# A change to a kernel

A Trainium2 kernel in raw Bass. Each change is traced through the code before it is run; then its result is given, and at the end why.

## The inputs

From the reference program:

~~~python
D_MODEL = 1024
BATCH = 1
SEQ = 512
DEPTH = 2
N_GROUPS = 4
MIX_WIDTH = D_MODEL
GROUP_WIDTH = MIX_WIDTH // N_GROUPS
HEAD_DIM = 64
GROUP_HEADS = GROUP_WIDTH // HEAD_DIM
Q_BLOCK = 128
MLA_Q_LORA = 192
MLA_KV_LORA = 128
MLA_NOPE_DIM = 64
MLA_ROPE_DIM = 32
MLA_V_DIM = HEAD_DIM
ROPE_THETA = 10000.0
IDX_HEADS = 4
IDX_DIM = 32
DSA_TOPK = 256
NSA_KV_DIM = HEAD_DIM
CMP_LEN = 32
CMP_STRIDE = 16
SEL_LEN = 64
SEL_TOPN = 16
WINDOW = 512
EPS = 1e-6
NEG_INF = -1e30
kernel_name = "hymba_mla_fox_dsa_nsa_adaln"
PROJ_WIDTH = sum(w for _, w in SEGMENTS)
_drawn_inputs = setup_inputs
def setup_inputs(seed: int = 0) -> dict:
    key = jax.random.key(seed)
    ks = jax.random.split(key, 20)
    f32 = jnp.float32
    nrm = lambda k, shape, s: jax.random.normal(k, shape, f32) * s
    D = D_MODEL
    return {
        "x": nrm(ks[0], (BATCH, SEQ, D), 1.0),
        "c": nrm(ks[1], (BATCH, D), 1.0),
        "rms_g": 1.0 + nrm(ks[2], (DEPTH, D), 0.05),
        "w_ada": nrm(ks[3], (DEPTH, D, 3 * D), 0.5 * D ** -0.5),
        "b_ada": nrm(ks[4], (DEPTH, 3 * D), 0.01),
        "w_in": nrm(ks[5], (DEPTH, D, PROJ_WIDTH), D ** -0.5),
        "mla_q_norm": 1.0 + nrm(ks[6], (DEPTH, MLA_Q_LORA), 0.05),
        "mla_w_uq": nrm(ks[7], (DEPTH, MLA_Q_LORA, GROUP_HEADS * (MLA_NOPE_DIM + MLA_ROPE_DIM)), MLA_Q_LORA ** -0.5),
        "mla_kv_norm": 1.0 + nrm(ks[8], (DEPTH, MLA_KV_LORA), 0.05),
        "mla_w_ukv": nrm(ks[9], (DEPTH, MLA_KV_LORA, GROUP_HEADS * (MLA_NOPE_DIM + MLA_V_DIM)), MLA_KV_LORA ** -0.5),
        "fox_b_f": 3.0 + nrm(ks[10], (DEPTH, GROUP_HEADS), 0.5),
        "nsa_cmp_pos": nrm(ks[11], (DEPTH, 2, CMP_LEN, NSA_KV_DIM), 0.1),
        "nsa_cmp_w1": nrm(ks[12], (DEPTH, 2, CMP_LEN * NSA_KV_DIM, NSA_KV_DIM), (CMP_LEN * NSA_KV_DIM) ** -0.5),
        "nsa_cmp_w2": nrm(ks[13], (DEPTH, 2, NSA_KV_DIM, NSA_KV_DIM), NSA_KV_DIM ** -0.5),
        "out_norm_g": 1.0 + nrm(ks[14], (DEPTH, MIX_WIDTH), 0.05),
        "w_out": nrm(ks[15], (DEPTH, MIX_WIDTH, D), MIX_WIDTH ** -0.5),
        "final_g": 1.0 + nrm(ks[16], (D,), 0.05),
    }
def setup_inputs(seed=0):
    import zlib
    import numpy as np
    out = dict(_drawn_inputs(seed))
    spreads = {}
    factors = {'b_ada': 2.789,
     'mla_q_norm': 8.0,
     'mla_kv_norm': 5.253,
     'fox_b_f': 11.797,
     'nsa_cmp_pos': 4.664,
     'out_norm_g': 3.214}
    for name, (base, spread) in spreads.items():
        noise = np.random.default_rng([zlib.crc32(name.encode()), seed]).standard_normal(out[name].shape)
        drawn = base * np.exp(spread * noise) if base else spread * noise
        out[name] = __import__('jax').numpy.asarray(drawn.astype(out[name].dtype))
    for name, factor in factors.items():
        out[name] = (out[name] * factor).astype(out[name].dtype)
    return out
~~~

## The kernel

This version passes the check below. Parts that the changes do not touch are left out, as marked.

~~~python
from contextlib import ExitStack
import numpy as np
import concourse.bass as bass
from concourse import mybir
F32 = mybir.dt.float32
BF16 = mybir.dt.bfloat16
ALU = mybir.AluOpType
ACT = mybir.ActivationFunctionType
AX_X = mybir.AxisListType.X
P = 128
D, SEQ, DEPTH = 1024, 512, 2
KD = D // P
NB = SEQ // P
H, HD = 4, 64
GW = H * HD
Q_LORA, KV_LORA, ROPE = 192, 128, 32
QK_W = HD + ROPE
# ... lines 18 to 20 left out
NCP = 32
# ... lines 22 to 31 left out
SPLIT_NAMES = list(SPLIT)
# ... lines 33 to 35 left out
RING = 3
N_GATE, N_SS = 4, 8
ADA_CHUNKS = 4
# ... lines 39 to 50 left out
UNITS = [(m, i, h) for m in MIXERS for i in range(NB) for h in range(H)]
NUN = len(UNITS)
OUT_COL = {"mla": 0, "fox": GW, "dsa": 2 * GW, "sel": 3 * GW, "win": 3 * GW}
FILLERS = SPLIT_NAMES[6:16]
PER_FILL = NUN // len(FILLERS)
CS_AT = 26
ADA_FROM = 44
CT_ORDER = [0, 1, 2, 3, 6, 7, 4, 5]
def main_items():
    items = []
    def split(c):
        return [("split", c, p) for p in range(PIECES)]
# ... lines 63 to 65 left out
    items += [("norm",)] + split(1) + [("first",)] + split(2)
    items += proj("A2") + split(3) + [("latr",)]
    items += proj("IQ") + split(4) + [("lat",)]
    items += proj("CM") + split(5) + [("blk",), ("uq",), ("ik",)]
    items += proj("FQ", 0) + [("ukv",), ("foxT",)] + proj("FQ", 1) + split(6) + [("idx", 1), ("hid",)]
    items += proj("FK", 0) + [("mq",), ("idx", 2)] + proj("FK", 1) + split(7) + [("mk",), ("kc",), ("idx", 3), ("fb",)]
    ada_chunks = (N_GATE + N_SS) * ADA_CHUNKS
    done_chunks = 0
    top = [(r, i) for r in range(TOPK // 8) for i in range(1, NB)]
    for t in range(NUN):
        items.append(("unit", t))
        name = FILLERS[t // PER_FILL]
        work = [(s, k) for s in steps_of(name) for k in range(KD)]
        n = t % PER_FILL
        mine = work[len(work) * n // PER_FILL:len(work) * (n + 1) // PER_FILL]
        for s in dict.fromkeys(s for s, _ in mine):
            ks = [k for q, k in mine if q == s]
            items.append(("proj", s, ks[0], ks[-1] + 1))
        c = SPLIT_NAMES.index(name) + 1
        if 1 <= n <= PIECES and t > PER_FILL:
            items.append(("split", c, n - 1))
        if t < len(top):
# ... lines 88 to 111 stand in the diff
    items += [("out", 6, 0, KD), ("x", 6), ("out", 7, 0, KD), ("x", 7), ("rms",)]
    return items
MAIN = main_items()
def ring_order():
    order = []
    for it in MAIN:
        if it[0] == "split" and it[2] == 0:
            order.append(("split", it[1]))
        elif it[0] in ("uq", "ukv"):
            order.append((it[0], 0))
        elif it[0] == "hid":
            order += [("cmpk", 0), ("cmpv", 0)]
        elif it[0] == "ada" and it[2] == 0:
            order.append(("ada", it[1]))
    return order
RING_UNITS = ring_order()
NR = len(RING_UNITS)
FIRST_UNITS = N_SS + 1
assert NR % RING == 0 and FIRST_UNITS % RING == 0
POS = {u: n for n, u in enumerate(RING_UNITS)}
def unit_width(u):
    kind, n = u
    if kind == "split":
# ... lines 135 to 139 left out
FIRST_W = N_SS * SLOT + KD * A1_W
# ... lines 141 to 148 left out
PR, PR_W = columns([("b_gate", KD), ("b_next", 2 * KD), ("rms_next", KD), ("out_g", KD), ("q_g", 2), ("kv_g", 1),
                    ("b_f", H), ("pos", 2 * CMP_J), ("w2k", 2 * HD), ("w2v", HD)])
P0, P0_W = columns([("b_first", 2 * KD), ("rms_first", KD), ("fin_g", KD), ("c", KD), ("mean", P), ("one", 1),
                    ("eps", 1), ("late", 1)])
CO, CO_W = columns([("ident", P), ("alibi", H * SEQ), ("mask", SEQ), ("cmpb", NB * H * NCP), ("cos", NB * 16),
                    ("sin", NB * 16), ("selrow", H * P), ("ones", SEQ)])
def program(nc, x_t, first, w_first, w_all, par, const, y_t):
    xs = nc.dram_tensor("xs", (P, KD, SEQ), F32).ap()
    with ExitStack() as ctx:
        def sb(name, shape, dt=F32):
            return ctx.enter_context(nc.sbuf_tensor(name, shape, dt))
        def sem(name):
            return ctx.enter_context(nc.semaphore(name))
        h_hi, h_lo = sb("h_hi", [P, KD, SEQ], F32R), sb("h_lo", [P, KD, SEQ], F32R)
        ring = sb("ring", [P, RING, SLOT])
        w_hi, w_lo = sb("w_hi", [P, 2, SLOT], F32R), sb("w_lo", [P, 2, SLOT], F32R)
        o_sb = sb("o_sb", [P, NB, D])
# ... lines 166 to 172 left out
        fb = sb("fb", [P, H, SEQ])
# ... lines 174 to 188 left out
        hidk, hidv = sb("hidk", [HD, NCP]), sb("hidv", [HD, H, NCP])
        kc2, vcd = sb("kc2", [P, NCP]), sb("vcd", [P, H, HD])
        pc = sb("pc", [P, NB, H, NCP])
        pct = sb("pct", [P, NB, P])
        cmx, cden, crec, cfac = (sb(n, [P, NB, H]) for n in ("cmx", "cden", "crec", "cfac"))
        nmx, rsum = sb("nmx", [P, NUN]), sb("rsum", [P, NUN])
        rinv, rfac = sb("rinv", [P, NUN]), sb("rfac", [P, NUN])
        otmp = sb("otmp", [P, GW])
        gss, gln, grs = (sb(n, [P, H, NB]) for n in ("gss", "gln", "grs"))
        pr_ = [sb(f"pr{n}", [P, SEQ]) for n in range(3)]
        pt = [sb(f"pt{n}", [P, SEQ]) for n in range(2)]
        ps = ctx.enter_context(nc.psum_tensor("ps", [P, 8, 512], F32))
        MISC = 1
        flat_o = o_sb[:, :, :].rearrange("p i d -> p (i d)")
        flat_s = sz[:, :, :].rearrange("p i d -> p (i d)")
        xT = flat_s.rearrange("p (k t) -> p k t", k=KD)
        xg = flat_o.rearrange("p (k t) -> p k t", k=KD)
# ... lines 206 to 221 left out
        rl = fb
        flat_fb = fb[:, :, :].rearrange("p h t -> p (h t)")
        ez_a, ez_b = (flat_fb[:, n:n + NB * GW].rearrange("p (i c) -> p i c", i=NB) for n in (0, NB * GW))
        ez_of = {0: o_sb[:, :, 2 * GW:3 * GW], 1: ez_a, 3: ez_b, 2: ez_a}
        sqr = [pr_[0], pr_[1]]
        sqa = pr_[2]
        def con(name):
            return cst[:, CO[name][0]:CO[name][1]]
        def par_(name):
            return prm[:, PR[name][0]:PR[name][1]]
        def fst(name):
            return prf[:, P0[name][0]:P0[name][1]]
        ident = con("ident")
        alibi = con("alibi").rearrange("p (h t) -> p h t", h=H)
        cosv = con("cos").rearrange("p (i e) -> p i e", i=NB).unsqueeze(2)
        sinv = con("sin").rearrange("p (i e) -> p i e", i=NB).unsqueeze(2)
        selrow = con("selrow").rearrange("p (h c) -> p h c", h=H)
        late, eps, one = fst("late"), fst("eps"), fst("one")
        w_loaded = [sem(f"w_loaded{n}") for n in range(RING)]
        s_hi = sem("s_hi")
        s_lo = sem("s_lo")
        w_done = sem("w_done")
        w_direct = sem("w_direct")
        w_ada = sem("w_ada")
# ... lines 246 to 253 stand in the diff
            return layer_sems[-1]
        arrived = lsem("arrived")
        s_xg, s_hhi, s_h = lsem("s_xg"), lsem("s_hhi"), lsem("s_h")
        s_proj, s_evac = lsem("s_proj"), lsem("s_evac")
        s_ikd, s_ikp, s_ikT = lsem("s_ikd"), lsem("s_ikp"), lsem("s_ikT")
        s_idx, s_relu, s_isc = lsem("s_idx"), lsem("s_relu"), lsem("s_isc")
        s_top, s_selm = lsem("s_top"), lsem("s_selm")
        s_lss, s_llr, s_lat, s_latp, s_latT = (lsem(n) for n in ("s_lss", "s_llr", "s_lat", "s_latp", "s_latT"))
        s_uq, s_uqe, s_ukv, s_ukve = lsem("s_uq"), lsem("s_uqe"), lsem("s_ukv"), lsem("s_ukve")
        s_rope = lsem("s_rope")
        s_mqp, s_mq, s_mkp, s_mk = lsem("s_mqp"), lsem("s_mq"), lsem("s_mkp"), lsem("s_mk")
        s_fa, s_fl, s_fls, s_flp, s_fcum = (lsem(n) for n in ("s_fa", "s_fl", "s_fls", "s_flp", "s_fcum"))
        s_fbp, s_fb = lsem("s_fbp"), lsem("s_fb")
        s_gd, s_ge, s_gsig = lsem("s_gd"), lsem("s_ge"), lsem("s_gsig")
        s_blk, s_hide, s_hid, s_kcp, s_kc = (lsem(n) for n in ("s_blk", "s_hide", "s_hid", "s_kcp", "s_kc"))
        s_cs, s_csub, s_cexp, s_pc = lsem("s_cs"), lsem("s_csub"), lsem("s_cexp"), lsem("s_pc")
        s_csum = lsem("s_csum")
        s_pctp, s_pct, s_cpv, s_co = lsem("s_pctp"), lsem("s_pct"), lsem("s_cpv"), lsem("s_co")
        s_sc, s_ttr, s_exp, s_tr = lsem("s_sc"), lsem("s_ttr"), lsem("s_exp"), lsem("s_tr")
        s_pta, s_ptd, s_pv, s_norm = lsem("s_pta"), lsem("s_ptd"), lsem("s_pv"), lsem("s_norm")
        s_sig, s_silu, s_grs, s_y = lsem("s_sig"), lsem("s_silu"), lsem("s_grs"), lsem("s_y")
        s_acc, s_adap, s_mod = lsem("s_acc"), lsem("s_adap"), lsem("s_mod")
        s_yp, s_oThi, s_oT = lsem("s_yp"), lsem("s_oThi"), lsem("s_oT")
# ... lines 277 to 287 left out
        PER_RING = 16 * (NR // RING)
        def raw(u):
            return ring[:, (FIRST_UNITS + POS[u]) % RING, 0:unit_width(u)]
        def wait_raw(eng, layer, u):
            n = FIRST_UNITS + POS[u]
            eng.wait_ge(w_loaded[n % RING], layer * PER_RING + 16 * (n // RING + 1))
        def wait_done(eng, layer, c):
            eng.wait_ge(w_done, layer * NSP + c + 1)
        def split_done(c):
            width = SPLIT[SPLIT_NAMES[c % NSP]][0]
            return [w[:, c % 2, 0:KD * width].rearrange("p (k c) -> p k c", k=KD) for w in (w_hi, w_lo)]
        def piece(c, p, view):
            n = KD * SPLIT[SPLIT_NAMES[c % NSP]][0] // PIECES
            return view[:, n * p:n * p + n]
        last_of = {n: steps_of(n)[-1] for n in SPLIT_NAMES}
        filler_steps = {s for n in FILLERS for s in steps_of(n)}
        BANK, before, user = {}, {}, {}
        for n, s in enumerate(STEPS):
            BANK[s] = 0 if s in filler_steps else n % 4
            before[s] = user.get(BANK[s])
            user[BANK[s]] = n
        N_PREP = sum(1 for s in STEPS if s not in filler_steps)
        def wait_step(eng, layer, s):
            if s == last_of[s[0]]:
# ... lines 312 to 318 stand in the diff
            sp.dma_start(prf[:], first).then_inc(first_loaded, 16)
            for n in range(FIRST_UNITS):
                w = SLOT if n < N_SS else KD * A1_W
                if n >= RING:
# ... lines 323 to 329 stand in the diff
            def used(layer, pos):
                if pos < 0:
                    n = FIRST_UNITS + pos
                    if layer == 0:
                        if n < N_SS:
                            sp.wait_ge(w_ada, n + 1)
                        else:
                            sp.wait_ge(s_lo, PIECES)
                        return
                    layer, pos = layer - 1, NR + pos
                kind, n = RING_UNITS[pos]
                if kind == "split":
                    sp.wait_ge(s_lo, PIECES * (layer * NSP + n + 1))
                elif kind == "ada":
                    sp.wait_ge(w_ada, N_SS + layer * (N_GATE + N_SS) + n + 1)
                else:
                    sp.wait_ge(w_direct, layer * 4 + ["uq", "ukv", "cmpk", "cmpv"].index(kind) + 1)
            def load(layer, pos):
                used(layer, pos - RING)
                n = (FIRST_UNITS + pos) % RING
                sp.dma_start(ring[:, n, 0:WIDTHS[pos]], w_all[layer, :, OFFSETS[pos]:OFFSETS[pos] + WIDTHS[pos]])\
                    .then_inc(w_loaded[n], 16)
            for layer in range(DEPTH):
                for pos in range(RING if layer else 0, NR - 2):
# ... lines 354 to 360 left out
                if layer + 1 < DEPTH:
                    for pos in range(RING):
# ... lines 363 to 370 left out
            for k in range(KD):
                sp.wait_ge(fin_out, k + 1)
                sp.dma_start(y_t[:, k, :], xT[:, k, :]).then_inc(y_stored, 16)
            sp.wait_ge(y_stored, 16 * KD)
        @block.tensor
        def _(pe):
            mm, tp = nc.tensor.matmul, nc.tensor.transpose
# ... lines 378 to 383 left out
            def three(out, lhs, rhs, k, start, stop):
                mm(out, lhs[0][k], rhs[0][k], start=start, stop=False)
                mm(out, lhs[0][k], rhs[1][k], start=False, stop=False)
                return mm(out, lhs[1][k], rhs[0][k], start=False, stop=stop)
            def operands(s):
                name, i, how = s
                ws = split_done(SPLIT_NAMES.index(name))
                hs = (h_hi, h_lo)
# ... lines 392 to 426 left out
            def ik(layer):
                take([4], (s_ikT, 1))
                pe.wait_ge(s_ikd, 1)
                for i in range(NB):
                    last = tp(ps[:, 4, P * i:P * i + P], ikd[:, i].rearrange("p g c -> p (g c)"), ident)
                last.then_inc(s_ikp, 1)
            def idx(layer, i):
# ... lines 434 to 437 left out
                for h in range(H):
                    r = slice(32 * h, 32 * h + 32)
                    last = mm(ps[:, 4 + h, 0:P * (i + 1)], iq[r, P * i:P * i + P], ikT[r, 0:P * (i + 1)],
                              start=True, stop=True)
                last.then_inc(s_idx, 1)
            def foxT(layer):
                take([4], (s_fcum, 1))
                pe.wait_ge(s_fls, 1)
                for i in range(NB):
                    last = tp(ps[0:H, 4, P * i:P * i + P], fls[:, i, :], ident)
                last.then_inc(s_flp, 1)
            def lat(layer):
                take([4, 5, 6], (s_latT, 1), (s_latT, 2), (s_latT, 3))
                pe.wait_ge(s_lat, 1)
                for i in range(NB):
                    tp(ps[:, 4, P * i:P * i + P], qn[:, i, 0:P], ident)
                    tp(ps[0:Q_LORA - P, 5, P * i:P * i + P], qn[:, i, P:Q_LORA], ident)
                    last = tp(ps[:, 6, P * i:P * i + P], kn[:, i, :], ident)
                last.then_inc(s_latp, 1)
            def uq(layer):
# ... lines 458 to 460 left out
                for i in range(NB):
                    take([4 + i], (s_uqe, i + 1))
                    mm(ps[:, 4 + i, 0:H * QK_W], qlT[0][:, P * i:P * i + P], w[:, 0:H * QK_W], start=True, stop=False)
                    last = mm(ps[:, 4 + i, 0:H * QK_W], qlT[1][0:64, P * i:P * i + P], w[0:64, H * QK_W:2 * H * QK_W],
                              start=False, stop=True)
                    last.then_inc(s_uq if i < NB - 1 else w_direct, 1)
            def ukv(layer):
                wait_raw(pe, layer, ("ukv", 0))
                pe.wait_ge(s_latT, 3)
                for i in range(NB):
                    take([4 + i], (s_ukve, i + 1))
                    last = mm(ps[:, 4 + i, :], klT[:, P * i:P * i + P], raw(("ukv", 0)), start=True, stop=True)
                    last.then_inc(s_ukv if i < NB - 1 else w_direct, 1)
            def hid(layer):
                take([4], (s_hid, 2))
                pe.wait_ge(s_blk, 2)
                for s, u in enumerate((("cmpk", 0), ("cmpv", 0))):
                    wait_raw(pe, layer, u)
                    w = raw(u).rearrange("p (j c) -> p j c", j=CMP_J)
                    for j in range(CMP_J):
                        last = mm(ps[0:HD, 4, NCP * s:NCP * s + N_CMP], w[:, j, :], blk[:, s, j, :],
                                  start=j == 0, stop=j == CMP_J - 1)
                    last.then_inc(w_direct, 1)
            def kc(layer):
                take([5, 6], (s_kc, 1), (s_kc, 2))
                pe.wait_ge(s_hid, 2)
                mm(ps[:, 5, 0:N_CMP], par_("w2k")[0:HD, :], hidk[:, 0:N_CMP], start=True, stop=True)
                mm(ps[:, 6, 0:HD], hidv[:, :, :].rearrange("p g n -> p (g n)"), par_("w2v")[0:HD, :],
                   start=True, stop=True).then_inc(s_kcp, 1)
            def heads(src, made, done):
                for h in range(H):
                    take([4 + h], (done, h + 1))
                    for i in range(NB):
                        last = tp(ps[0:QK_W, 4 + h, P * i:P * i + P], src[:, i, h, :], ident)
# ... lines 495 to 501 left out
            def fbT(layer):
                for h in range(H):
                    take([4 + h], (s_fb, h + 1))
                    mm(ps[:, 4 + h, :], selrow[0:H, h, :], fcum[:, :], start=True, stop=True).then_inc(s_fbp, 1)
            def cs(layer, odd):
# ... lines 507 to 510 left out
                for i in range(NB):
                    for h in (odd, odd + 2):
                        r = slice(64 * odd, 64 * odd + 64)
                        c = odd * 256 + (i * 2 + h // 2) * NCP
                        last = mm(ps[:, MISC, c:c + N_CMP], nq[r, h // 2, P * i:P * i + P], kc2[r, 0:N_CMP],
                                  start=True, stop=True)
                last.then_inc(s_cs, 1)
            def cmp_turn(layer):
                pe.wait_ge(s_csum, 1)
                pe.wait_ge(s_pc, 1)
                for i in range(NB):
                    last = tp(ps[:, MISC, P * i:P * i + P], pc[:, i].rearrange("p h n -> p (h n)"), ident)
                last.then_inc(s_pctp, 1)
            def cmp_values(layer, half):
                pe.wait_ge(s_pct, 1) if half == 0 else pe.wait_ge(s_co, 1)
                for i in (2 * half, 2 * half + 1):
                    c = (i % 2) * GW
                    last = mm(ps[:, MISC, c:c + GW], pct[:, i, :], vcd[:, :, :].rearrange("p h e -> p (h e)"),
                              start=True, stop=True)
                last.then_inc(s_cpv, 1)
            def scores(u):
# ... lines 532 to 540 left out
                if u >= 2:
                    pe.wait_ge(s_ttr, u - 1)
# ... lines 543 to 553 left out
                last = mm(ps[:, n, 0:w], lhs, rhs, start=True, stop=not masked)
                if m == "fox":
                    last = mm(ps[:, n, w - P:w], identb[:, :], maskb[:, :], start=False, stop=True)
                elif masked:
                    last = mm(ps[:, n, 0:w], identb[:, :], selm[i][:, :], start=False, stop=True)
                last.then_inc(s_sc, 1)
            def turn(u):
# ... lines 561 to 564 left out
                for j in range(i + 1):
                    last = tp(ps[:, 4 + u % 2, P * j:P * j + P], pr_[u % 3][:, P * j:P * j + P], ident)
                last.then_inc(s_tr, 1)
            def values(u):
# ... lines 569 to 575 left out
                for j in range(i + 1):
                    v = {"mla": v_tm[:, j, HD * h:HD * h + HD], "fox": fv[:, j, HD * h:HD * h + HD],
                         "dsa": dv[:, j, HD * h:HD * h + HD], "sel": nv[:, j, 0:HD], "win": nv[:, j, HD:2 * HD]}[m]
                    c = HD * h
                    last = mm(ps[:, 6 + g % 2, c:c + HD], pt[u % 2][:, P * j:P * j + P], v, start=j == 0, stop=j == i)
                last.then_inc(s_pv, 1)
            def unit(layer, t):
                if t < NUN:
                    scores(t)
                if 2 <= t < NUN + 2:
                    turn(t - 2)
                if t >= 3:
                    values(t - 3)
            def adasum(layer, n):
                pe.wait_ge(s_acc, n + 1)
                if n:
                    pe.wait_ge(s_mod, n)
                else:
                    pe.wait_ge(s_co, 2)
                for m in range(2):
                    last = mm(ps[:, MISC, m:m + 1], acc[:, n % 2, P * m:P * m + P], one, start=True, stop=True)
                last.then_inc(s_adap, 1)
# ... lines 598 to 607 stand in the diff
                if k0 == 0 and n == 0:
                    pe.wait_ge(s_evac, len(STEPS))
# ... lines 610 to 615 stand in the diff
                for j in range(k0, k1):
                    k = CT_ORDER[j]
                    pe.wait_ge(s_oT, j + 1)
                    lhs = [[w[:, k, P * (n % 2):P * (n % 2) + P]] for w in ws]
                    rhs = [[h[:, k, :]] for h in (h_hi, h_lo)]
                    last = three(ps[:, n % 4, :], lhs, rhs, 0, j == 0, j == KD - 1)
                if k1 == KD:
                    last.then_inc(w_done if n % 2 else s_out, 1)
            def rms(layer):
                pe.wait_ge(s_sqa, KD - 2)
                mm(ps[:, 7, :], fst("mean"), sqa[:, :], start=True, stop=False)
                pe.wait_ge(s_sq, KD)
                mm(ps[:, 7, :], fst("mean"), sqr[(KD - 1) % 2][:, :], start=False, stop=True).then_inc(s_ms, 1)
            do = {"first": first_unit, "proj": proj, "ik": ik, "idx": idx, "foxT": foxT, "lat": lat, "uq": uq,
# ... lines 630 to 640 stand in the diff
                for m in range(2):
                    last = mm(ps[:, 7, m:m + 1], acc[:, n % 2, P * m:P * m + P], one, start=True, stop=True)
# ... lines 643 to 648 stand in the diff
                    if kind in do:
                        do[kind](layer, *args)
                pe.sem_inc(arrived, 1)
                pe.wait_ge(go, layer + 1)
        @block.scalar
        def _(act):
            a, cp = nc.scalar.activation, nc.scalar.copy
            lo, hi = slice(0, 64), slice(64, P)
            def split(layer, c, p, wait=True):
                if wait and p == 0:
                    wait_raw(act, layer, ("split", c))
                    if c >= 2:
                        wait_done(act, layer, c - 2)
                src = raw(("split", c)) if wait else ring[:, N_SS % RING, :]
                cp(piece(c, p, w_hi[:, c % 2, :]), piece(c, p, src)).then_inc(s_hi, 1)
            def norm(layer):
                for k in range(KD):
                    act.wait_ge(s_xg, k + 1)
                    a(h_hi[:, k, :], xg[:, k, :], ACT.Identity, bias=mod[:, k:k + 1]).then_inc(s_hhi, 1)
            def evac(layer, s, k0, k1):
# ... lines 669 to 697 left out
                else:
# ... lines 699 to 701 left out
                    a(ez_of[g][:, i, :], bank[:, 0:GW], ACT.Exp, scale=-1.0)
# ... lines 703 to 707 left out
            def latr(layer):
                act.wait_ge(s_fa, 1)
                link(a(fe[:, :, :], fa[:, :, :], ACT.Exp, scale=-1.0))
# ... lines 711 to 714 left out
                a(llr[:, 0, :], lss[:, 0, :], ACT.Ln, bias=eps, scale=1.0 / Q_LORA)
                link(a(llr[:, 1, :], lss[:, 1, :], ACT.Ln, bias=eps, scale=1.0 / KV_LORA))
                a(lss[:, :, :], llr[:, :, :], ACT.Exp, scale=-0.5).then_inc(s_llr, 1)
# ... lines 718 to 720 left out
            def idx(layer, i):
# ... lines 722 to 725 left out
                a(rl[:, :, 0:w], ps[:, 4:8, 0:w], ACT.Relu, scale=H ** -0.5).then_inc(s_relu, 1)
            def lat(layer):
                act.wait_ge(s_latp, 1)
                g = par_("q_g")
                a(qlT[0], ps[:, 4, :], ACT.Copy, scale=g[:, 0:1]).then_inc(s_latT, 1)
                a(qlT[1][0:64, :], ps[0:64, 5, :], ACT.Copy, scale=g[0:64, 1:2]).then_inc(s_latT, 1)
                a(klT, ps[:, 6, :], ACT.Copy, scale=par_("kv_g")).then_inc(s_latT, 1)
# ... lines 733 to 748 left out
            def hid(layer):
                act.wait_ge(w_direct, layer * 4 + 4)
                hp = ps[0:HD, 4, 0:2 * NCP].rearrange("p (s n) -> p s n", s=2)[:, :, 0:N_CMP]
                a(hide[:, :, 0:N_CMP], hp, ACT.Exp, scale=-1.0).then_inc(s_hide, 1)
            def kc(layer):
                act.wait_ge(s_kcp, 1)
                cp(kc2[:, 0:N_CMP], ps[:, 5, 0:N_CMP]).then_inc(s_kc, 1)
                for h in range(H):
                    r = slice(NCP * h, NCP * h + NCP)
                    last = cp(vcd[r, h, :], ps[r, 6, 0:HD])
# ... lines 759 to 763 left out
            def fbT(layer):
                act.wait_ge(s_isc, H * (NB - 1))
                for h in range(H):
                    act.wait_ge(s_fbp, h + 1)
                    cp(fb[:, h, :], ps[:, 4 + h, :]).then_inc(s_fb, 1)
            def csoft(layer):
                act.wait_ge(s_csub, 1)
                a(pc[:, :, :, 0:N_CMP], pc[:, :, :, 0:N_CMP], ACT.Exp).then_inc(s_cexp, 1)
            def cmp_turn(layer):
                act.wait_ge(s_pctp, 1)
                cp(pct[:, :, :].rearrange("p i q -> p (i q)"), ps[:, MISC, :]).then_inc(s_pct, 1)
            def unit(layer, t):
                if t < NUN:
                    w = P * (UNITS[t][1] + 1)
                    buf = pr_[t % 3][:, 0:w]
                    act.wait_ge(s_ttr, t + 1)
                    a(buf, buf, ACT.Exp, bias=nmx[:, t:t + 1], scale=-1.0, accum_out=rsum[:, t:t + 1]).then_inc(s_exp, 1)
                u = t - 2
                if 0 <= u < NUN and u % 2 == 0:
                    w = P * (UNITS[u][1] + 1)
                    act.wait_ge(s_tr, u + 1)
# ... lines 785 to 796 stand in the diff
                    link(last)
                link(a(gln[:, m, :], gss[:, m, :], ACT.Ln, bias=eps, scale=1.0 / GW))
                a(grs[:, m, :], gln[:, m, :], ACT.Exp, scale=-0.5).then_inc(s_grs, 1)
# ... lines 800 to 806 stand in the diff
                    act.wait_ge(s_sqa, k - 2)
                dst = sqa if k == 0 else sqr[k % 2]
                a(dst[:, :], xT[:, k, :], ACT.Square).then_inc(s_sq, 1)
            def rms(layer):
                act.wait_ge(s_ms, 1)
                link(a(rb[:, :], ps[:, 7, :], ACT.Ln, bias=eps))
                link(a(rb[:, :], rb[:, :], ACT.Exp, scale=-0.5))
# ... lines 814 to 827 stand in the diff
            act.wait_ge(w_loaded[N_SS % RING], 16 * (N_SS // RING + 1))
            for p in range(PIECES):
# ... lines 830 to 835 stand in the diff
                for kind, *args in MAIN:
                    if kind in do:
                        do[kind](layer, *args)
                act.sem_inc(arrived, 1)
                act.wait_ge(go, layer + 1)
        @block.vector
        def _(dve):
            v = nc.vector
            def heads_of(ap):
                return ap.rearrange("p (h e) -> p h e", h=H)
            def norm(layer):
                for k in range(KD + 1):
                    if k < KD:
                        v.scalar_tensor_tensor(out=xg[:, k, :], in0=xT[:, k, :], scalar=gs[:, k:k + 1], in1=rb[:, :],
                                               op0=ALU.mult, op1=ALU.mult).then_inc(s_xg, 1)
                    if k:
                        dve.wait_ge(s_hhi, k)
                        v.scalar_tensor_tensor(out=h_lo[:, k - 1, :], in0=xg[:, k - 1, :], scalar=mod[:, k - 1:k],
                                               in1=h_hi[:, k - 1, :].bitcast(F32), op0=ALU.add,
                                               op1=ALU.subtract).then_inc(s_h, 1)
            def latr(layer):
                dve.wait_ge(s_evac, STEP_NO[last_of["A1"]] + 1)
                bf = par_("b_f").unsqueeze(1).broadcast_to([P, NB, H])
# ... lines 859 to 884 left out
            def blocks(layer):
                dve.wait_ge(s_evac, STEP_NO[last_of["CM"]] + 1)
                pos = par_("pos").rearrange("p (s j) -> p s j", s=2)
# ... lines 888 to 923 left out
            def hid(layer):
# ... lines 925 to 929 left out
                v.tensor_tensor(hidv[:, :, 0:N_CMP], hp[:, 1:2, :].broadcast_to([HD, H, N_CMP]),
# ... lines 931 to 944 left out
            def csoft(layer):
                cb = con("cmpb").rearrange("p (i h n) -> p i h n", i=NB, h=H)[:, :, :, 0:N_CMP]
                pcv = pc[:, :, :, 0:N_CMP]
# ... lines 948 to 958 left out
            def cmp_turn(layer):
                dve.wait_ge(s_cexp, 1)
                link(v.tensor_reduce(cden[:, :, :], pc[:, :, :, 0:N_CMP], AX_X, ALU.add))
# ... lines 962 to 965 left out
            def cmp_out(layer, half):
                dve.wait_ge(s_cpv, half + 1)
                for i in (2 * half, 2 * half + 1):
                    o = heads_of(ps[:, MISC, (i % 2) * GW:(i % 2) * GW + GW])
                    fac = cfac[:, i].unsqueeze(2).broadcast_to([P, H, HD])
                    last = v.tensor_tensor(heads_of(o_sb[:, i, 3 * GW:4 * GW]), o, fac, ALU.mult)
                last.then_inc(s_co, 1)
            def normalise(g):
# ... lines 974 to 982 left out
                dst = o_sb[:, i, OUT_COL[m]:OUT_COL[m] + GW]
# ... lines 984 to 989 left out
            def unit(layer, t):
                if t < NUN:
                    m, i, h = UNITS[t]
                    w = P * (i + 1)
                    bias = {"mla": con("mask")[:, SEQ - w:SEQ], "fox": fb[:, h, 0:w]}.get(m, alibi[:, h, SEQ - w:SEQ])
# ... lines 995 to 997 left out
                    scale = QK_W ** -0.5 if m == "mla" else HD ** -0.5
                    v.tensor_tensor_reduce(pr_[t % 3][:, 0:w], ps[:, 2 + t % 2, 0:w], bias, -scale, 3e38,
                                           ALU.add, ALU.min, nmx[:, t:t + 1]).then_inc(s_ttr, 1)
                u = t - 2
                if 0 <= u < NUN and u % 2 == 1:
# ... lines 1003 to 1010 left out
            def silu(layer, g):
                silus.append(g)
                dve.wait_ge(s_sig, len(silus))
                z = sz[:, :, GW * g:GW * g + GW]
                v.tensor_tensor(z, z, ez_of[g], ALU.mult).then_inc(s_silu, 1)
            grs_order = [0, 1, 3, 2]
            def gn(layer, m):
                dve.wait_ge(s_grs, grs_order.index(m) + 1)
                dve.wait_ge(s_silu, silus.index(m) + 1)
                for i in range(NB):
                    o = o_sb[:, i, GW * m:GW * m + GW]
                    last = v.scalar_tensor_tensor(out=o, in0=o, scalar=grs[:, m, i:i + 1],
                                                  in1=sz[:, i, GW * m:GW * m + GW], op0=ALU.mult, op1=ALU.mult)
                last.then_inc(s_y, 1)
# ... lines 1025 to 1033 left out
            def ada(layer, n, c):
                if c == 0:
                    wait_raw(dve, layer, ("ada", n))
                    if n >= 2:
                        dve.wait_ge(s_adap, n - 1)
                u = ("ada", n)
                def wait(last, k):
                    if k == KD - 1:
                        last.then_inc(w_ada, 1)
                        dve.wait_ge(w_ada, layer * (N_GATE + N_SS) + N_SS + n + 1)
                        dve.sem_inc(s_acc, 1)
                    else:
                        link(last)
                ada_chunk(raw(u).rearrange("p (k c) -> p k c", k=KD), n, c, wait)
            def adasum(layer, n):
                dve.wait_ge(s_adap, n + 1)
                c = 2 * KD + 2 * n if n < N_GATE else 2 * (n - N_GATE)
                b = par_("b_gate")[:, 2 * n:2 * n + 2] if n < N_GATE else par_("b_next")[:, c:c + 2]
                v.tensor_tensor(mod[:, c:c + 2], ps[:, MISC, 0:2], b, ALU.add).then_inc(s_mod, 1)
                if n == N_GATE + N_SS - 1:
                    dve.wait_ge(s_mod, n + 1)
                    link(v.scalar_tensor_tensor(out=gs[:, :], in0=mod[:, KD:2 * KD], scalar=1.0, in1=par_("rms_next"),
                                                op0=ALU.add, op1=ALU.mult))
# ... lines 1057 to 1063 stand in the diff
                    dve.wait_ge(s_out, k // 2 + 1)
                else:
                    wait_done(dve, layer, NSP - 4 + k // 2)
                if k == 0:
                    dve.wait_ge(x_moved, layer * (16 * (KD + 1)) + 32)
                v.scalar_tensor_tensor(out=xT[:, k, :], in0=ps[:, k % 4, :], scalar=mod[:, 2 * KD + k:2 * KD + k + 1],
                                       in1=xT[:, k, :], op0=ALU.mult, op1=ALU.add).then_inc(s_x, 1)
            do = {"norm": norm, "latr": latr, "blk": blocks, "uq": uq, "ukv": ukv, "foxT": foxT, "idx": idx,
# ... lines 1072 to 1082 stand in the diff
            dve.wait_ge(setup_sum, 2)
            v.tensor_tensor(sc[:, :], sct[:, :], fst("c"), ALU.mult).then_inc(setup_dve, 1)
            dve.wait_ge(setup_dve, 1)
            count = [2]
# ... lines 1087 to 1093 stand in the diff
                            last.then_inc(w_ada, 1)
                        else:
                            count[0] += 1
                            last.then_inc(setup_sum, 1)
                            dve.wait_ge(setup_sum, count[0])
                    ada_chunk(ring[:, n % RING, :].rearrange("p (k c) -> p k c", k=KD), n, c, wait)
                if n:
                    first_mod(n - 1)
            first_mod(N_SS - 1)
# ... lines 1103 to 1115 stand in the diff
                dve.wait_ge(par_loaded, layer * 16 + 16)
                for kind, *args in MAIN:
                    if kind in do:
                        do[kind](layer, *args)
                dve.wait_ge(s_x, KD)
                dve.sem_inc(arrived, 1)
                dve.wait_ge(go, layer + 1)
            for k in range(KD):
                v.scalar_tensor_tensor(out=xT[:, k, :], in0=xT[:, k, :], scalar=fst("fin_g")[:, k:k + 1], in1=rb[:, :],
                                       op0=ALU.mult, op1=ALU.mult).then_inc(fin_out, 1)
        @block.gpsimd
        def _(pool):
            g = nc.gpsimd
            def split(layer, c, p, src=None):
                pool.wait_ge(s_hi, layer * (PIECES * NSP) + PIECES * c + p + 1)
                src = raw(("split", c)) if src is None else src
                g.tensor_tensor(piece(c, p, w_lo[:, c % 2, :]), piece(c, p, src),
                                piece(c, p, w_hi[:, c % 2, :]).bitcast(F32), ALU.subtract).then_inc(s_lo, 1)
            def x(layer, k):
# ... lines 1135 to 1139 left out
            for p in range(PIECES):
                split(0, 0, p, ring[:, N_SS % RING, :])
            with pool.Fori(0, DEPTH) as layer:
                for kind, *args in MAIN:
                    if kind == "split":
                        split(layer, *args)
# ... lines 1146 to 1150 left out
def _constants():
# ... lines 1152 to 1160 left out
    put("ident", np.eye(P))
# ... lines 1162 to 1176 left out
def kernel(x, c, rms_g, w_ada, b_ada, w_in, mla_q_norm, mla_w_uq, mla_kv_norm, mla_w_ukv, fox_b_f,
# ... lines 1178 to 1209 left out
    def loaded_unit(kind, n, l):
        nxt = (l + 1) % DEPTH
        if kind == "split":
            return split_unit(SPLIT_NAMES[n % NSP], l if n < NSP else nxt)
        if kind == "ada":
            return ada[l, ..., 2 * D + 256 * n:][..., :256] if n < N_GATE else ada[nxt, ..., 256 * (n - N_GATE):][..., :256]
# ... lines 1216 to 1218 left out
    w_first = np.concatenate([ada[0, ..., 256 * n:256 * n + 256].reshape(P, -1) for n in range(N_SS)]
# ... lines 1220 to 1229 left out
    put("out_g", cols(out_norm_g))
# ... lines 1231 to 1240 left out
    for name, a in (("b_first", b_cols[0, :, :2 * KD]), ("rms_first", rms_cols[0]), ("fin_g", cols(final_g)),
                    ("c", cols(c[0])), ("mean", 1.0 / D), ("one", 1.0), ("eps", EPS), ("late", late)):
# ... lines 1243 to 1247 left out
    arrays = {k: np.ascontiguousarray(v) for k, v in arrays.items()}
    nc = bacc.Bacc("TRN2", target_bir_lowering=False, num_devices=1, dynamic_dma_scratch_size=1024)
    aps = [nc.dram_tensor(k, v.shape, mybir.dt.from_np(v.dtype), kind="ExternalInput").ap() for k, v in arrays.items()]
# ... lines 1251 to 1255 left out
~~~

## The check

Each version is built for the chip and then run in the instruction-level simulator with its race detector on. The run must end, and the outputs must be finite and agree with the reference within bounds. A version can fail by a data race, a semaphore race, a deadlock, NaN or inf, wrong values, a read of memory that it has not written, or a refusal by the build. The simulator fills memory that was never written with NaN and refuses most reads of bytes that still belong to an earlier tile. The race detector takes semaphore waits and drains, with what follows from them, as order. Queue order serves between TensorE's matmuls and transposes, except in the row-tile case below; on another engine it does not order a compute instruction's write after an earlier compute instruction's read, whatever the distance. It also counts as data races, when nothing orders them, two engines on one PSUM bank and 32-partition quadrant, reads included; two matmuls from different row tiles of one tiling mode into one bank and quadrant; and two Pool instructions in which different Q7 cores both read or both write the same 16 partitions, the cores being counted from each operand's start partition. A wait on an engine's compute instruction covers its earlier compute instructions. Most reads of SBUF or PSUM bytes last written under another tensor's name are refused, padding included.

## Change 1, to the kernel above

~~~diff
--- before.py
+++ after.py
@@ -88,24 +88,26 @@
             items.append(("top",) + top[t])
         if t == len(top):
             items.append(("selm",))
-        if t >= PER_FILL and n == 1 and FILLERS[t // PER_FILL - 1][:2] == "GZ":
-            items.append(("silu", int(FILLERS[t // PER_FILL - 1][2])))
+        last = FILLERS[t // PER_FILL - 1]
+        if t >= PER_FILL and last[:2] == "GZ" and n in (1, 3):
+            items.append(("sig" if n == 1 else "silu", int(last[2])))
         for at, what in ((CS_AT, ("cs", 0)), (CS_AT + 1, ("cs", 1)), (CS_AT + 2, ("csoft",)), (CS_AT + 4, ("cturn",)),
-                         (CS_AT + 6, ("cval", 0)), (CS_AT + 8, ("cval", 1)), (22, ("gn", 0)), (68, ("gn", 1)),
-                         (76, ("gn", 3))):
+                         (CS_AT + 6, ("cval", 0)), (CS_AT + 8, ("cval", 1)), (20, ("gss", 0)), (22, ("gn", 0)), (60, ("gss", 1)), (68, ("gn", 1)),
+                         (70, ("gss", 3)), (76, ("gn", 3))):
             if t == at:
                 items.append(what)
         if t >= ADA_FROM:
             upto = ada_chunks * (t - ADA_FROM + 1) // (NUN - ADA_FROM)
             for j in range(done_chunks, upto):
                 items.append(("ada", j // ADA_CHUNKS, j % ADA_CHUNKS))
-                if j % ADA_CHUNKS == 0 and j:
+                if j % ADA_CHUNKS == 2 and j > ADA_CHUNKS:
                     items.append(("adasum", j // ADA_CHUNKS - 1))
             done_chunks = upto
     assert done_chunks == ada_chunks
-    items += [("unit", NUN), ("unit", NUN + 1), ("silu", 2), ("unit", NUN + 2), ("adasum", N_GATE + N_SS - 1)] + split(17)
-    items += [("gn", 2)] + [("yT", k) for k in CT_ORDER[:6]]
-    items += [("out", 0, 0, 6), ("out", 1, 0, 6)] + [("yT", k) for k in CT_ORDER[6:]]
+    items += [("unit", NUN), ("sig", 2), ("adasum", N_GATE + N_SS - 1)] + [("yT", k) for k in CT_ORDER[:2]]
+    items += [("unit", NUN + 1)] + [("yT", k) for k in CT_ORDER[2:4]] + [("unit", NUN + 2), ("silu", 2), ("gss", 2)]
+    items += [("yT", k) for k in CT_ORDER[4:6]] + [("gn", 2), ("out", 0, 0, 6), ("out", 1, 0, 6)] + split(17)
+    items += [("yT", k) for k in CT_ORDER[6:]]
     items += [("out", 0, 6, KD), ("out", 1, 6, KD), ("x", 0), ("x", 1)] + split(18)
     items += [("out", 2, 0, KD), ("x", 2), ("out", 3, 0, KD), ("x", 3)] + split(19)
     items += [("out", 4, 0, KD), ("x", 4), ("out", 5, 0, KD), ("x", 5)] + split(20)
@@ -246,8 +248,8 @@
         par_loaded, first_loaded, const_loaded = sem("par_loaded"), sem("first_loaded"), sem("const_loaded")
         x_moved = sem("x_moved")
         go = sem("go")
-        setup_act, setup_dve, setup_pe = sem("setup_act"), sem("setup_dve"), sem("setup_pe")
-        setup_sum, fin_out, y_stored = sem("setup_sum"), sem("fin_out"), sem("y_stored")
+        setup_act, setup_dve, setup_pe, setup_ms = (sem(n) for n in ("setup_act", "setup_dve", "setup_pe", "setup_ms"))
+        setup_fill, setup_sum, fin_out, y_stored = sem("setup_fill"), sem("setup_sum"), sem("fin_out"), sem("y_stored")
         layer_sems = []
         def lsem(name):
             layer_sems.append(sem(name))
@@ -312,7 +314,7 @@
                 wait_done(eng, layer, SPLIT_NAMES.index(s[0]))
             else:
                 eng.wait_ge(s_proj, sum(1 for q in STEPS[:STEP_NO[s] + 1] if q != last_of[q[0]]))
-        SETUP_DVE = 1 + N_SS + 6
+        SETUP_DVE = 1 + N_SS + 3
         block = ctx.enter_context(nc.Block())
         @block.sync
         def _(sp):
@@ -323,7 +325,7 @@
                     if n - RING < N_SS:
                         sp.wait_ge(w_ada, n - RING + 1)
                 sp.dma_start(ring[:, n % RING, 0:w], w_first[:, n * SLOT:n * SLOT + w]).then_inc(w_loaded[n % RING], 16)
-                if n == RING - 1:
+                if n == N_SS - 3:
                     sp.dma_start(xT, x_t).then_inc(x_moved, 16)
             sp.dma_start(cst[:], const).then_inc(const_loaded, 16)
             sp.dma_start(prm[:], par[0]).then_inc(par_loaded, 16)
@@ -598,10 +600,12 @@
             def yT(layer, k):
                 j = CT_ORDER.index(k)
                 pe.wait_ge(s_y, 3 if j < 6 else 4)
-                if j >= 2:
+                if j < 2:
+                    pe.wait_ge(s_ttr, NUN - 1 + j)
+                else:
                     pe.wait_ge(s_oT, j - 1)
                 for i in range(NB):
-                    last = tp(ps[:, 4 + j % 2, P * i:P * i + P], o_sb[:, i, P * k:P * k + P], ident)
+                    last = tp(ps[:, 2 + j % 2, P * i:P * i + P], o_sb[:, i, P * k:P * k + P], ident)
                 last.then_inc(s_yp, 1)
             def out(layer, n, k0, k1):
                 c = NSP - 4 + n // 2
@@ -610,6 +614,8 @@
                     pe.wait_ge(s_mod, N_GATE + N_SS)
                 if k0 == 0 and n % 2 == 0:
                     pe.wait_ge(s_lo, layer * (PIECES * NSP) + PIECES * (c + 1))
+                if n == 2:
+                    pe.wait_ge(s_oT, KD)
                 if k0 == 0 and n >= 4:
                     pe.wait_ge(s_x, n - 3)
                 ws = split_done(c)
@@ -630,11 +636,12 @@
                   "ukv": ukv, "hid": hid, "kc": kc, "mq": mqT, "mk": mkT, "fb": fbT, "cs": cs, "cturn": cmp_turn,
                   "cval": cmp_values, "unit": unit, "adasum": adasum, "yT": yT, "out": out, "rms": rms}
             pe.wait_ge(first_loaded, 16)
-            for k in range(KD):
-                pe.wait_ge(setup_act, k + 2)
-                last = mm(ps[:, 6, :], fst("mean"), xg[:, k, :], start=k == 0, stop=k == KD - 1)
-            last.then_inc(setup_pe, 1)
             for n in range(N_SS):
+                if n == N_SS - 2:
+                    for k in range(KD):
+                        pe.wait_ge(setup_act, k + 2)
+                        last = mm(ps[:, 6, :], fst("mean"), xg[:, k, :], start=k == 0, stop=k == KD - 1)
+                    last.then_inc(setup_ms, 1)
                 pe.wait_ge(w_ada, n + 1)
                 if n:
                     pe.wait_ge(setup_dve, 1 + n)
@@ -643,6 +650,7 @@
                 last.then_inc(setup_pe, 1)
             pe.wait_ge(const_loaded, 16)
             pe.wait_ge(setup_dve, SETUP_DVE)
+            pe.wait_ge(setup_fill, 3)
             with pe.Fori(0, DEPTH) as layer:
                 pe.wait_ge(par_loaded, layer * 16 + 16)
                 for kind, *args in MAIN:
@@ -785,12 +793,12 @@
                     if u >= 2:
                         act.wait_ge(s_pv, u - 1)
                     cp(pt[0][:, 0:w], ps[:, 4, 0:w]).then_inc(s_pta, 1)
-            def silu(layer, g):
+            def sigmoid(layer, g):
                 act.wait_ge(s_evac, STEP_NO[last_of[f"GZ{g}"]] + 1)
                 link(a(ez_of[g], ez_of[g], ACT.Ln, bias=1.0))
                 a(ez_of[g], ez_of[g], ACT.Exp, scale=-1.0).then_inc(s_sig, 1)
             gn_order = {0: 1, 1: 2, 3: 3, 2: 4}
-            def gn(layer, m):
+            def group_norm(layer, m):
                 act.wait_ge(s_norm, {0: 4, 1: 8, 3: 16, 2: 20}[m])
                 for i in range(NB):
                     last = a(junk[:, :], o_sb[:, i, GW * m:GW * m + GW], ACT.Square, accum_out=gss[:, m, i:i + 1])
@@ -800,7 +808,7 @@
             def yT(layer, k):
                 act.wait_ge(s_yp, CT_ORDER.index(k) + 1)
                 j = CT_ORDER.index(k)
-                a(h_hi[:, k, :], ps[:, 4 + j % 2, :], ACT.Copy, scale=par_("out_g")[:, k:k + 1]).then_inc(s_oThi, 1)
+                a(h_hi[:, k, :], ps[:, 2 + j % 2, :], ACT.Copy, scale=par_("out_g")[:, k:k + 1]).then_inc(s_oThi, 1)
             def x(layer, k):
                 act.wait_ge(s_x, k + 1)
                 if k >= 3:
@@ -814,14 +822,14 @@
             do = {"split": split, "norm": norm, "first": first_unit, "proj": evac, "latr": latr, "ik": ik, "idx": idx,
                   "lat": lat, "uq": uq, "ukv": ukv, "hid": hid, "kc": kc,
                   "mq": lambda layer: heads(mq, s_mqp, s_mq), "mk": lambda layer: heads(mk, s_mkp, s_mk),
-                  "fb": fbT, "csoft": csoft, "cturn": cmp_turn, "unit": unit, "silu": silu, "gn": gn, "yT": yT, "x": x, "rms": rms}
+                  "fb": fbT, "csoft": csoft, "cturn": cmp_turn, "unit": unit, "sig": sigmoid, "gss": group_norm, "yT": yT, "x": x, "rms": rms}
             nc.scalar.preload_act_table_set("natural_log_exp_and_others")
             act.wait_ge(first_loaded, 16)
             a(sct[:, :], fst("c"), ACT.Exp, scale=-1.0).then_inc(setup_act, 1)
             act.wait_ge(x_moved, 16)
             for k in range(KD):
                 a(xg[:, k, :], xT[:, k, :], ACT.Square).then_inc(setup_act, 1)
-            act.wait_ge(setup_pe, 1)
+            act.wait_ge(setup_ms, 1)
             a(rb[:, :], ps[:, 6, :], ACT.Ln, bias=eps).then_inc(setup_act, 1)
             act.wait_ge(setup_act, KD + 2)
             a(rb[:, :], rb[:, :], ACT.Exp, scale=-0.5).then_inc(setup_act, 1)
@@ -830,6 +838,7 @@
                 split(0, 0, p, wait=False)
             act.wait_ge(const_loaded, 16)
             act.wait_ge(setup_dve, SETUP_DVE)
+            act.wait_ge(setup_fill, 3)
             with act.Fori(0, DEPTH) as layer:
                 link = linker(act, a_link)
                 act.wait_ge(par_loaded, layer * 16 + 16)
@@ -1057,7 +1066,7 @@
             def yT(layer, k):
                 j = CT_ORDER.index(k)
                 dve.wait_ge(s_oThi, j + 1)
-                v.scalar_tensor_tensor(out=h_lo[:, k, :], in0=ps[:, 4 + j % 2, :], scalar=par_("out_g")[:, k:k + 1],
+                v.scalar_tensor_tensor(out=h_lo[:, k, :], in0=ps[:, 2 + j % 2, :], scalar=par_("out_g")[:, k:k + 1],
                                        in1=h_hi[:, k, :].bitcast(F32), op0=ALU.mult, op1=ALU.subtract).then_inc(s_oT, 1)
             def x(layer, k):
                 if k % 2 == 0:
@@ -1072,11 +1081,13 @@
                   "hid": hid, "top": top, "selm": select, "csoft": csoft, "cturn": cmp_turn, "cval": cmp_out,
                   "unit": unit, "silu": silu, "gn": gn, "ada": ada, "adasum": adasum, "yT": yT, "x": x}
             dve.wait_ge(first_loaded, 16)
-            dve.wait_ge(setup_act, 1)
             def first_mod(n):
-                dve.wait_ge(setup_pe, n + 2)
+                dve.wait_ge(setup_pe, n + 1)
                 v.tensor_tensor(mod[:, 2 * n:2 * n + 2], ps[:, 7, 0:2], fst("b_first")[:, 2 * n:2 * n + 2],
                                 ALU.add).then_inc(setup_dve, 1)
+            for t in (hidv, pc, vcd):
+                v.memset(t[...], 0.0).then_inc(setup_fill, 1)
+            dve.wait_ge(setup_act, 1)
             v.tensor_scalar(sct[:, :], sct[:, :], 1.0, None, ALU.add).then_inc(setup_sum, 1)
             dve.wait_ge(setup_sum, 1)
             v.reciprocal(sct[:, :], sct[:, :]).then_inc(setup_sum, 1)
@@ -1087,7 +1098,7 @@
             for n in range(N_SS):
                 dve.wait_ge(w_loaded[n % RING], 16 * (n // RING + 1))
                 if n >= 2:
-                    dve.wait_ge(setup_pe, n)
+                    dve.wait_ge(setup_pe, n - 1)
                 for c in range(ADA_CHUNKS):
                     def wait(last, k):
                         if k == KD - 1:
@@ -1103,13 +1114,11 @@
             dve.wait_ge(setup_dve, 1 + N_SS)
             v.scalar_tensor_tensor(out=gs[:, :], in0=mod[:, KD:2 * KD], scalar=1.0, in1=fst("rms_first"),
                                    op0=ALU.add, op1=ALU.mult).then_inc(setup_dve, 1)
-            v.memset(hidv[:, :, :], 0.0).then_inc(setup_dve, 1)
-            v.memset(pc[:, :, :, :], 0.0).then_inc(setup_dve, 1)
-            v.memset(vcd[:, :, :], 0.0).then_inc(setup_dve, 1)
             dve.wait_ge(const_loaded, 16)
             v.tensor_copy(identb[:, :], ident).then_inc(setup_dve, 1)
             v.tensor_copy(maskb[:, :], con("mask")[:, SEQ - P:SEQ]).then_inc(setup_dve, 1)
             dve.wait_ge(setup_dve, SETUP_DVE)
+            dve.wait_ge(setup_fill, 3)
             dve.wait_ge(setup_act, KD + 3)
             with dve.Fori(0, DEPTH) as layer:
                 link = linker(dve, d_link)
~~~

### Trace

1. Hunks in order.
   - Items: `silu` splits into `sig` (n=1) and `silu` (n=3); new `gss` items at 20, 60, 70; `adasum` moves from j%4==0 to j%4==2; the tail interleaves `yT` with the last units and puts `split(17)` after `out` 0 and 1.
   - Semaphores: `setup_ms` and `setup_fill` are new; `SETUP_DVE` becomes 1+8+3.
   - SP: the `xT` load moves from n=2 to n=5.
   - `yT`: PSUM banks 4,5 become 2,3 on PE, ACT and DVE, with an `s_ttr` wait; `out` n=2 gains `wait_ge(s_oT, KD)`.
   - PE setup: the mean matmuls move to n=6 and signal `setup_ms`.
   - DVE setup: three memsets move to the front, and the `setup_pe` thresholds drop by one.

2. Constants. `setup_dve` increments are: `sc` 1, `first_mod` 8, `gs` 1, `identb` 1, `maskb` 1, which is 12 = 1+8+3. `setup_fill` gets 3, and PE, ACT and DVE each wait for 3 before their loops. Both are made by `sem`, outside `layer_sems`, so the layer reset list does not hold them. `hidv`, `pc` and `vcd` are own `sb` tensors, and every printed later accessor is on an engine that waits `setup_fill`.

3. Does setup deadlock? SP loads n=0,1,2 freely; n=5 waits `w_ada` 3, then `xT` is issued. DVE n=0,1 have no PE wait; n=2 waits `setup_pe` 1, given by PE's n=0 after `w_ada` 1. `first_mod(0)` waits `setup_pe` 1, and PE n=1 waits `setup_dve` 2, which is `sc` plus `first_mod(0)`. At n=6 PE waits `setup_act` up to 9 = Exp plus eight squares; these need only `x_moved`, which needs `w_ada` 3. DVE n=6 needs `setup_pe` 5, and n=7 needs 6, both met before or without the mean block. `first_mod(6)` needs `setup_pe` 7, after the mean block. The chain has no cycle.

4. Setup races. `acc[:, n%2]` is rewritten at n=2 after matmul n=0, count 1 = n-1. Bank 7 is overwritten at n after `setup_dve` 1+n, which covers the read by `first_mod(n-1)`. Bank 6 is read by ACT after `setup_ms` 1; the matmuls of bank 6 precede that increment on PE. `rb` is read by DVE after `setup_act` KD+3 = 11: 1+8+2. Consistent.

5. Gate items. `FILLERS` is 10 names, `PER_FILL` = 80/10 = 8 (20 normalised groups by four heads, from `s_norm` up to 20). For the passing code `gn(0)` at 22 needed its silu at 8(f+1)+1, so f≤1, and the new silu is at 19 at the latest. `gn(1)` at 68 gives f≤7 and silu ≤67; `gn(3)` at 76 gives f≤8 and silu ≤75. So `silus.index(m)` finds its entry at build. `sig` and `silu` share one order, so `s_sig` counts match `len(silus)`.

6. Can `ez_a` be overwritten by GZ2's evacuation while the delayed `silu(1)` still reads it? `silu(1)` is at 67 or earlier in DVE's list, and GZ2 is the last filler (its `sig` stands in the tail), evacuated from t=73 on. The guarding wait, if any, lies in lines 699 to 701, left out. Program lists of two engines are not an order, but ACT's unit t waits `s_ttr` t+1, which follows `silu(1)` in DVE's list by t=68, and a wait on an engine's compute instruction covers its earlier compute instructions. That orders it.

7. `gss(0)` at t=20 waits `s_norm` 4. Unit 15's `values` runs in PE `unit(18)`, and the last normalise must fit in `unit(82)`, a lag of three or less, so DVE reaches it by unit 18. `gss(1)` needs 8 by t=34, `gss(3)` needs 16 by t=66; they run at 60 and 70. None waits on later ACT work. `s_grs` order stays 0,1,3,2. The `junk` tensor's placement is left out.

8. `adasum`. j=6 gives n=0, j=10 gives n=1, j=46 gives n=10, and the tail gives n=11: twelve, none doubled. `ada(2,0)` at j=8 waits `s_adap` 1, made by PE's `adasum(0)` at j=6 after `s_acc` 1 from j=3. `ada(11,0)` at j=44 waits 10, made at j=42. MISC is rewritten only after `s_mod` n.

9. Banks 2 and 3 in the tail. `scores(78)` uses bank 2 and its DVE reader is `s_ttr` number 79; `scores(79)` uses bank 3, number 80. `yT` j=0 waits NUN-1 = 79, j=1 waits 80. For j=2, `s_oT` 1 covers the DVE read of bank 2, which itself followed ACT's read through `s_oThi`. `out` 2 waits `s_oT` 8 before bank 2; `out` 3 follows it on PE. The Trainium skill's PSUM page says two engines on one bank and quadrant at once collide; these waits keep PE, ACT and DVE apart. `turn(79)` uses bank 5, no longer shared with `yT`.

10. Early writes of `h_hi` and `h_lo`. ACT's `yT` writes `h_hi` after `s_yp`, whose transposes follow all filler projections in PE's list; DVE follows by `s_oThi`. `o_sb` columns for k = 0,1,2,3,6,7 are groups 0,1,3, final at `s_y` 3. Group 2 is transposed only after `s_y` 4.

11. Tail deadlock. PE: unit 80, adasum 11, yT j=0,1, unit 81, j=2,3, unit 82, j=4,5, out 0,1. DVE: unit 80, adasum, yT 0,1, unit 81 (the odd `ptd` for 79), yT 2,3, unit 82 with the normalise of group 19, silu, yT 4,5, gn 2. ACT: `gss(2)` waits `s_norm` 20, which DVE reaches after yT 3, already served. PE's `values(79)` in unit 82 needs only DVE unit 81. `gn(2)` needs `s_grs` 4 from `gss(2)`. No cycle.

12. Does `out` 0 need `split(17)`, now listed later? `c = NSP - 4 + n // 2`; the last splits are 17 to 20, and 16 projection names plus four output chunks give NSP = 20, so `out` 0 uses c=16, split during the last filler. `split(17)` needs `wait_done` 15, a projection. `out` 2 uses 17. `ring_order` still sees 17 after every `ada`, so ring positions are unchanged.

13. The reload of `xT` over `sz` has its wait in left-out lines; the printed `gn(2)`, the last `sz` reader, still gives the fourth `s_y`. `t[...]` on a tensor is an indexing form otherwise unseen here, and the full-tensor access it names is legal for a VectorE memset.

14. No fault was found. The riskiest access is the early `yT` transpose into bank 2 or 3, closed by `pe.wait_ge(s_ttr, NUN - 1 + j)`. The forecast is a pass, with residual risk in the unseen `sz` reload wait and `junk`.

Verdict before the run: it passes the check (chance of passing: 85 in 100).

### Result

The version passed the check.

## Why change 1 passed

A near version failed with a data race:

~~~text
PsumBankConflict: PSUM bank conflict (core 0): PE WRITE(ps) and the earlier Activation READ(ps) both use PSUM bank 4, partitions 0-31, and nothing orders them: the earlier instruction is Activation instruction #347 and engine PE is only synchronized with Activation instructions through #343.
Prior Instruction I-3784 : ACT TensorCopy wait:S[s_pv]>=77 out=[dt.float32@pt0_set:[[512, 128], [1, 512]]] in=[dt.float32@ps_set+2048:[[4096, 128], [1, 512]]]  update:S[s_pta]++1
[cut]
~~~

From that version to this one:

~~~diff
--- before.py
+++ after.py
@@ -601,8 +601,10 @@
                 j = CT_ORDER.index(k)
                 pe.wait_ge(s_y, 3 if j < 6 else 4)
-                if j >= 2:
+                if j < 2:
+                    pe.wait_ge(s_ttr, NUN - 1 + j)
+                else:
                     pe.wait_ge(s_oT, j - 1)
                 for i in range(NB):
-                    last = tp(ps[:, 4 + j % 2, P * i:P * i + P], o_sb[:, i, P * k:P * k + P], ident)
+                    last = tp(ps[:, 2 + j % 2, P * i:P * i + P], o_sb[:, i, P * k:P * k + P], ident)
                 last.then_inc(s_yp, 1)
             def out(layer, n, k0, k1):
@@ -613,4 +615,6 @@
                 if k0 == 0 and n % 2 == 0:
                     pe.wait_ge(s_lo, layer * (PIECES * NSP) + PIECES * (c + 1))
+                if n == 2:
+                    pe.wait_ge(s_oT, KD)
                 if k0 == 0 and n >= 4:
                     pe.wait_ge(s_x, n - 3)
@@ -805,5 +809,5 @@
                 act.wait_ge(s_yp, CT_ORDER.index(k) + 1)
                 j = CT_ORDER.index(k)
-                a(h_hi[:, k, :], ps[:, 4 + j % 2, :], ACT.Copy, scale=par_("out_g")[:, k:k + 1]).then_inc(s_oThi, 1)
+                a(h_hi[:, k, :], ps[:, 2 + j % 2, :], ACT.Copy, scale=par_("out_g")[:, k:k + 1]).then_inc(s_oThi, 1)
             def x(layer, k):
                 act.wait_ge(s_x, k + 1)
@@ -1063,5 +1067,5 @@
                 j = CT_ORDER.index(k)
                 dve.wait_ge(s_oThi, j + 1)
-                v.scalar_tensor_tensor(out=h_lo[:, k, :], in0=ps[:, 4 + j % 2, :], scalar=par_("out_g")[:, k:k + 1],
+                v.scalar_tensor_tensor(out=h_lo[:, k, :], in0=ps[:, 2 + j % 2, :], scalar=par_("out_g")[:, k:k + 1],
                                        in1=h_hi[:, k, :].bitcast(F32), op0=ALU.mult, op1=ALU.subtract).then_inc(s_oT, 1)
             def x(layer, k):
~~~

The riskiest spot is the first two `yT` items, which now come after `unit(80)` and the last `adasum`, ahead of `unit(81)` and `unit(82)`. They write `ps[:, 2 + j % 2, ...]`. The last earlier readers of those banks are the DVE reductions of units 78 (bank 2) and 79 (bank 3). `pe.wait_ge(s_ttr, NUN - 1 + j)` asks for 79 and 80, which are those two increments. For j≥2, `s_oT` j-1 covers both readers of the bank, since DVE's `yT` itself waits on `s_oThi`. `out` 2 reuses bank 2 and is held by `pe.wait_ge(s_oT, KD)`.

The near version kept `4 + j % 2` and for j<2 waited only on `s_y`, not on a reader of the bank. Its message names an ACT copy from bank 4 to `pt0` that waits `s_pv`>=77, so u-1 = 77 and u = 78: the evacuation of `turn(78)`, done in ACT's `unit(80)`. PE had synchronised through #343, the copy is #347. The message does not give the line of the PE write, but after `turn(78)` the next PE write to bank 4 in the list is `yT` j=0: `turn(79)` writes bank 5, and `adasum` writes bank 1. The repair takes `yT` off banks 4 and 5. In the old kernel `yT` stood after `unit(NUN + 2)`, so `values(78)`, which reads `pt[0]`, came first and likely waited on `s_pta` (left-out lines).

The deciding rule, stated by the message and the PSUM skill page: two engines on one bank and quadrant need an order, reads included.

On a chip. No chip run of this version is shown, and a pass in the simulator leaves that open.

The trace in hindsight. The forecast was right. Step 9 decided it: it gave banks 2 and 3 their last readers, `s_ttr` 79 and 80, then `s_oT` 1 and `s_oT` 8, and noted that bank 5 is no longer shared with `yT`. The near version's fault is the bank 4 side of that sharing. Recounted: `setup_dve` 12, `setup_act` 11, eleven `adasum` items in the loop plus one in the tail, NSP 20. Step 7 leaned on left-out lines for the normalise lag and `junk`, step 13 for the `sz` reload wait. The pass shows that the simulator found no race or hang in either; the left-out waits themselves stay unseen.

To carry over. When PE work that writes PSUM is moved ahead of the last steps of a software pipeline, list each target bank's last reader on ACT and DVE and check that PE waits for that reader at the new place, the first trips without a steady-state wait above all.
